# A change to a kernel

A Trainium2 kernel in raw Bass. Each change is traced through the code before it is run; then its result is given, and at the end why.

## The inputs

From the reference program:

~~~python
D_MODEL = 1024
BATCH = 1
SEQ = 256
DEPTH = 1
GRID_W = 64
HEAD_DIM = 64
NA_HEADS = 8
NA_KH_MAX = 8
NA_KW = 16
NA_WIDTH = NA_HEADS * HEAD_DIM
SWA_Q_HEADS = 8
SWA_KV_HEADS = 2
SWA_WINDOW = 128
SWA_BLOCK = 128
SWA_Q_WIDTH = SWA_Q_HEADS * HEAD_DIM
SWA_KV_WIDTH = SWA_KV_HEADS * HEAD_DIM
ROPE_THETA = 500000.0
ROPE_DIM = HEAD_DIM // 4
D_FF = 4 * D_MODEL
IN_WIDTH = 3 * NA_WIDTH + SWA_Q_WIDTH + 2 * SWA_KV_WIDTH + 2 * D_MODEL
IN_SPLITS = [
    NA_WIDTH,
    2 * NA_WIDTH,
    3 * NA_WIDTH,
    3 * NA_WIDTH + SWA_Q_WIDTH,
    3 * NA_WIDTH + SWA_Q_WIDTH + SWA_KV_WIDTH,
    3 * NA_WIDTH + SWA_Q_WIDTH + 2 * SWA_KV_WIDTH,
    3 * NA_WIDTH + SWA_Q_WIDTH + 2 * SWA_KV_WIDTH + D_MODEL,
]
DEEPNORM_ALPHA = (2.0 * DEPTH) ** 0.25
DEEPNORM_BETA = (8.0 * DEPTH) ** -0.25
LN_EPS = 1e-5
MASK_VALUE = -1e30
DEPTH_2 = 2
N_A = DEPTH_2 // 2
N_B = DEPTH_2 - N_A
POOL_WINDOWS = (2, 4, 8, 16)
N_POOL_GROUPS = len(POOL_WINDOWS)
N_KV_HEADS = 4
WINDOW = 128
def setup_inputs(seed=0):
    out = dict(first_inputs(seed))
    for name, value in second_inputs(seed + 1).items():
        if name != "x":
            out[name + "_2"] = value
    return out
def setup_inputs(seed=0):
    import zlib
    import numpy as np
    out = dict(_drawn_inputs(seed))
    spreads = {}
    factors = {'b_in': 6.442,
     'na_rpb': 8.0,
     'swa_sink': 8.0,
     'w_branch_swa': 2.695,
     'b_ff1': 3.956,
     'sinks_2': 3.289,
     'ffn_conv_b_2': 3.724}
    for name, (base, spread) in spreads.items():
        noise = np.random.default_rng([zlib.crc32(name.encode()), seed]).standard_normal(out[name].shape)
        drawn = base * np.exp(spread * noise) if base else spread * noise
        out[name] = __import__('jax').numpy.asarray(drawn.astype(out[name].dtype))
    for name, factor in factors.items():
        out[name] = (out[name] * factor).astype(out[name].dtype)
    return out
~~~

## The kernel

This version passes the check below. Parts that the changes do not touch are left out, as marked.

~~~python
from contextlib import ExitStack
import numpy as np
import concourse.bass as bass
from concourse import mybir
F32 = mybir.dt.float32
F32R = mybir.dt.float32r
BF16 = mybir.dt.bfloat16
I32 = mybir.dt.int32
ALU = mybir.AluOpType
ACT = mybir.ActivationFunctionType
AX_X = mybir.AxisListType.X
P = 128
T = 256
TT = T // P
D = 1024
DC = D // P
# ... lines 17 to 28 left out
MASKED = -1e30
SCALE = float(HD) ** -0.5
POOL_WINDOWS = (2, 4, 8, 16)
BAND0 = P + POOL_WINDOWS[-1]
# ... lines 33 to 38 stand in the diff
U_BRANCH = U_GATE + 8
U_WOUT = U_BRANCH + 4
U_FF = U_WOUT + 4
PAIRS1 = F1 // (2 * P)
U_POOL = U_FF + 2 * PAIRS1
U_GLU0 = U_POOL + 1
PAIRS2 = F2 // (2 * P)
U_KV = U_GLU0 + 3 * PAIRS2
U_Q = U_KV + 2
U_WO = U_Q + 4
U_GLU1 = U_WO + 4
N_UNITS = U_GLU1 + 3 * PAIRS2
SWAPS = {U_BRANCH + 1: U_BRANCH + 2, U_BRANCH + 2: U_BRANCH + 1, U_FF + 2 * PAIRS1 - 4: U_FF + 2 * PAIRS1 - 3, U_FF + 2 * PAIRS1 - 3: U_FF + 2 * PAIRS1 - 4}
# ... lines 52 to 58 stand in the diff
    if j == PAIRS2 - 1:
        return base + 3 * j - 2, base + 3 * j - 1
    return (base + 3 * j - 1, base + 3 * j) if j else (base, base + 1)
def output_tile_units():
    units = list(range(U_QKV, U_BRANCH))
    units += [U_FF] + [U_FF + 1 + 2 * j for j in range(PAIRS1 - 2)] + [U_FF + 2 * PAIRS1 - 4]
    for base in (U_GLU0, U_GLU1):
        units += [n for j in range(PAIRS2) for n in glu_ups(base, j)]
    units += list(range(U_KV, U_WO))
# ... lines 68 to 88 left out
X_LN0, X_O1, X_MIXED, X_LN1, X_POOL, X_FFN0, X_KV, X_Q, X_O2, X_FFN1 = range(10)
# ... lines 90 to 103 left out
    at, out = 0, {}
# ... lines 105 to 125 left out
class Straight:
    def unit(self, n):
        return n
    def landed(self, n):
        return 16 * (n // RING + 1)
    def up(self, q):
# ... lines 132 to 134 left out
class Looped:
    def __init__(self, i, ups, pairs):
        self.i, self.ups, self.pairs = i, ups, pairs
    def unit(self, n):
        return n + 6 * self.i
    def landed(self, n):
        return 16 * (n // RING + 1) + 32 * self.i
    def up(self, q):
# ... lines 143 to 145 left out
STRAIGHT = Straight()
GLU_ROUNDS = (PAIRS2 - 5) // 2
def build(nc, x, w_stream, params, consts, bands, rpb, positions, out):
    ctx = ExitStack()
    with ctx:
        def sb(name, shape, dt=F32):
            return ctx.enter_context(nc.sbuf_tensor(name, shape, dt))
        def sem(name):
            return ctx.enter_context(nc.semaphore(name))
        w32 = [sb(f"w32_{s}", [P, UNIT]) for s in range(RING)]
        w_hi = [sb(f"w_hi{s}", [P, UNIT], F32R) for s in range(RING)]
        w_lo = [sb(f"w_lo{s}", [P, UNIT], F32R) for s in range(RING)]
        x_hi = [sb(f"x_hi{s}", [P, DC, T], F32R) for s in range(2)]
        x_lo = [sb(f"x_lo{s}", [P, DC, T], F32R) for s in range(2)]
        mid = sb("mid", [P, 6, 2, T], F32R)
# ... lines 161 to 214 left out
        tmp_rot = [gates[:, 12:14, :], gates[:, 14:16, :]]
        angle = [scores[0][:, 0:T], scores[0][:, T:2 * T], scores[1][:, 0:T], scores[1][:, T:2 * T]]
        v_tok2 = v_tok[:, :, 0:4 * HD]
        up = [ctx.enter_context(nc.psum_tensor(f"up{b}", [P, 2 * T], F32)) for b in range(RING)]
# ... lines 219 to 231 stand in the diff
        swa_bank = [down[2], down[3], up[1], aux]
        x_landed = [sem(f"x_landed{t}") for t in range(TT)]
        par_landed = sem("par_landed")
        con_landed = sem("con_landed")
        pos_landed = sem("pos_landed")
        bias_landed = sem("bias_landed")
        w_landed = [sem(f"w_landed{s}") for s in range(RING)]
        w_hi_ready = sem("w_hi_ready")
        w_lo_ready = sem("w_lo_ready")
        unit_done = sem("unit_done")
        up_read = sem("up_read")
        x_hi_ready = sem("x_hi_ready")
        x_ready = sem("x_ready")
# ... lines 245 to 254 left out
        dve_chain = sem("dve_chain")
# ... lines 256 to 264 left out
        wout_done = sem("wout_done")
# ... lines 266 to 284 left out
        rot_read = sem("rot_read")
# ... lines 286 to 301 left out
        wo_done = sem("wo_done")
# ... lines 303 to 329 left out
        def hi_ready(fill, c):
            return hi_count[fill] + (c // 2 if fill == X_MIXED else c) + 1
# ... lines 332 to 342 left out
        def _(sp):
            for t in range(TT):
                sp.dma_start(x_tok[:, t, :], x[t * P:(t + 1) * P, :]).then_inc(x_landed[t], 16)
            for n in range(RING):
                sp.dma_start(w32[n][:, :], w_stream[n]).then_inc(w_landed[n], 16)
                if n == 0:
                    sp.dma_start(par[:, :], params).then_inc(par_landed, 16)
            def load_bias(rr):
                at = GRID_ROWS - 3 - rr
                sp.dma_start(bias_na[rr * GRID_W:(rr + 1) * GRID_W, :, :],
# ... lines 353 to 358 stand in the diff
            sp.dma_start(pos_i[:, :], positions.partition_broadcast(P)).then_inc(pos_landed, 16)
            load_bias(0)
            for n in range(RING + 1, 2 * RING + 1):
                load_unit(n)
# ... lines 363 to 366 left out
            for swapped, first_after in STREAM_BREAKS:
                rounds = (swapped - first) // RING
                with sp.Fori(0, rounds) as i:
                    for k in range(RING):
                        s = (first + k) % RING
                        sp.wait_ge(w_lo_ready, first - RING + k + 1 + RING * i)
                        sp.dma_start(w32[s][:, :], w_stream[bass.ds(first + k + RING * i, 1), :, :]
                                     .rearrange("a p n -> p (a n)")).then_inc(w_landed[s], 16)
# ... lines 375 to 378 left out
            for t in range(TT):
                for q in range(2):
                    sp.wait_ge(x_new, 4 * POST.index(FFNPOST1) + 2 * t + q + 1)
                    sp.dma_start(out[t * P:(t + 1) * P, q * HALF:(q + 1) * HALF], tok(res, t, q)).then_inc(out_stored, 16)
            sp.wait_ge(out_stored, 16 * 2 * TT)
        @block.gpsimd
        def _(pool):
# ... lines 386 to 438 left out
            pool.wait_ge(x_ready, DC * X_LN1 + DC)
# ... lines 440 to 448 left out
            def glu_products(rounds, base):
                def product(at, j, j0):
                    pool.wait_ge(gelu_ready, at.pair(j + 1))
                    pool.wait_ge(conv_ready, at.pair(j + 1))
                    if j > j0:
                        pool.wait_ge(mid_ready, PAIRS1 + at.pair(j))
# ... lines 455 to 469 left out
            glu_products(PAIRS2, U_GLU1)
            for t in range(TT):
                inverse_root(FFNPOST1, t)
        @block.scalar
        def _(act):
            chain = Chain(act, act_chain)
# ... lines 476 to 483 stand in the diff
                a.activation(hi_of(n), w32[s][:, :], ACT.Copy).then_inc(w_hi_ready, 1)
            def next_split(at, n):
                if n + RING < N_UNITS:
                    split(at, n + RING)
            split(STRAIGHT, 0)
            act.wait_ge(par_landed, 16)
            for c in range(DC):
                if c % 2 == 0:
                    act.wait_ge(ln0_turned, c // 2 + 1)
                a.activation(x_hi[X_LN0 % 2][:, c, :], turned_chunk(c), ACT.Identity, bias=pcol("ln0_b", c),
                             scale=pcol("ln0_g", c)).then_inc(x_hi_ready, 1)
# ... lines 495 to 505 left out
            for n in range(U_QKV, U_GATE):
# ... lines 507 to 516 left out
                act.wait_ge(unit_done, n + 1)
# ... lines 518 to 533 left out
            def probs_out(h, width):
# ... lines 535 to 537 left out
                a.activation(probs_t[h % 2][:, 0:width], down[2][:, 0:width], ACT.Copy).then_inc(pt_ready, 1)
            def attention_out(h, fill, chunk):
                act.wait_ge(o_done, h + 1)
                bank = down[3] if fill == X_O2 else (down[3], aux)[chunk % 2]
                a.activation(x_hi[fill % 2][:, chunk, :], bank[:, 0:T], ACT.Copy).then_inc(x_hi_ready, 1)
# ... lines 543 to 547 left out
            for p in range(8):
# ... lines 549 to 554 left out
                act.wait_ge(unit_done, n + 1)
# ... lines 556 to 567 left out
            for gr in range(4):
# ... lines 569 to 571 left out
                a.activation(x_hi[X_MIXED % 2][:, 2 * gr:2 * gr + 2, :], raw[:, 2 * gr:2 * gr + 2, :], ACT.Copy,
                             scale=0.5).then_inc(x_hi_ready, 1)
# ... lines 574 to 579 left out
            for c in range(DC):
                if c % 2 == 0:
                    act.wait_ge(x_turned, 4 * TURN_LN1 + c // 2 + 1)
                a.activation(x_hi[X_LN1 % 2][:, c, :], turned_chunk(c), ACT.Identity, bias=pcol("ln1_b", c),
                             scale=pcol("ln1_g", c)).then_inc(x_hi_ready, 1)
            next_split(STRAIGHT, U_WOUT + 3)
            def relu_square(at, n, j):
                s = n % RING
                act.wait_ge(unit_done, at.unit(n + 1))
# ... lines 589 to 594 left out
                act.wait_ge(up_read, at.up(UP_INDEX[n] + 1))
# ... lines 596 to 604 left out
            act.wait_ge(x_ready, DC * X_LN1 + DC)
# ... lines 606 to 627 left out
            for t in range(TT):
# ... lines 629 to 631 left out
                if t == 0:
                    act.wait_ge(band_landed, 16)
                    act.wait_ge(rstd_ready, ROOT[MIXPRE0, 0] + 1)
                    part = band.rearrange("p (g n) -> p g n", g=len(POOL_WINDOWS))[:, :, 0:BAND0]
                    a.activation(part, part, ACT.Copy, scale=stat[:, MIXPRE0, 2:3]).then_inc(band_scaled, 1)
            load_rows(row_b, 4, row_b_landed)
            next_split(STRAIGHT, U_FF + 2 * PAIRS1 - 1)
            for c in range(DC):
                if c % 2 == 0:
                    act.wait_ge(diff_done, c // 2 + 1)
                a.activation(x_hi[X_POOL % 2][:, c, :], diff[c // 2][:, (c % 2) * T:(c % 2 + 1) * T], ACT.Copy,
                             scale=pcol("mix_pre0", c)).then_inc(x_hi_ready, 1)
            for t in range(TT):
                for q in range(2):
                    if 2 * t + q < 3:
                        act.wait_ge(pool_done, 2 * t + q + 1)
                    else:
                        act.wait_ge(unit_done, U_POOL + 1)
                    mean_square(MIXPOST0, t, q, down[2 * t + q][:, :], sq_ready)
            next_split(STRAIGHT, U_POOL)
            def fill(k_post, k_pre, fills):
# ... lines 653 to 657 left out
                for c in range(DC):
                    if c % 2 == 0:
                        act.wait_ge(x_turned, 4 * TURN[k_post] + c // 2 + 1)
                    a.activation(x_hi[which % 2][:, c, :], turned_chunk(c), ACT.Copy, scale=pcol(name, c))\
                        .then_inc(x_hi_ready, 1)
# ... lines 663 to 665 left out
                for name, which in fills[1:]:
                    for c in range(DC):
                        if c % 2 == 0:
                            act.wait_ge(x_ready, DC * fills[0][1] + c + 2)
                        a.activation(x_hi[which % 2][:, c, :], turned_chunk(c), ACT.Copy, scale=pcol(name, c))\
                            .then_inc(x_hi_ready, 1)
            def post_squares(base, n_last, k):
                for t in range(TT):
                    if t:
                        next_split(STRAIGHT, n_last - 1)
                    for q in range(2):
                        if 2 * t + q < 3:
                            act.wait_ge(down_done, DOWN_BASE[base] + 2 * t + q + 1)
                        else:
                            act.wait_ge(unit_done, n_last + 1)
                        mean_square(k, t, q, down[2 * t + q][:, :], sq_ready)
            def glu_pair(at, base, layer, j):
# ... lines 683 to 688 left out
                for kind in range(2):
                    act.wait_ge(up_read, at.up(UP_INDEX[units[kind]] + 1))
                    if layer or j:
                        act.wait_ge(mid_f32, at.pair(first + j))
                    for t in range(2):
                        col = 16 * at.pair(j) + 8 * kind + 4 * t
# ... lines 695 to 708 left out
            def glu(base, layer):
# ... lines 710 to 712 left out
                glu_pair(STRAIGHT, base, layer, 2)
                with act.Fori(0, GLU_ROUNDS) as i:
                    at = Looped(i, 4, 2)
                    glu_pair(at, base, layer, 3)
                    glu_pair(at, base, layer, 4)
                for j in range(3 + 2 * GLU_ROUNDS, PAIRS2):
                    glu_pair(STRAIGHT, base, layer, j)
            fill(MIXPOST0, FFNPRE0, [("ffn_pre0", X_FFN0)])
            load_rows(row_a, 5, row_a_landed)
            glu(U_GLU0, 0)
            post_squares(U_GLU0, U_GLU0 + 3 * PAIRS2 - 1, FFNPOST0)
# ... lines 724 to 729 stand in the diff
                act.wait_ge(unit_done, n + 1)
                a.activation(proj[:, tiles:tiles + 2, :], pair_view(up[n % RING][:, :]), ACT.Copy).then_inc(up_read, 1)
            def exps2(h):
                g = 16 + h
                act.wait_ge(negmax_ready, g + 1)
                act.wait_ge(pt_done, g - 2)
                for t, (lo, hi) in enumerate(spans2):
                    ins = a.activation(probs[g % 3][:, lo:hi], down[h % 2][:, lo:hi], ACT.Exp,
# ... lines 738 to 754 left out
            next_split(STRAIGHT, U_Q + 1)
            for p in range(8):
                if p + 1 < 8:
                    exps2(2 * p + 2)
                probs_out(16 + 2 * p, P + T)
                if p + 1 < 8:
                    exps2(2 * p + 3)
                    sinks2(p + 1)
# ... lines 763 to 776 stand in the diff
            post_squares(U_GLU1, U_GLU1 + 3 * PAIRS2 - 1, FFNPOST1)
        @block.tensor
        def _(pe):
            m = nc.tensor.matmul
            def product(out_ap, w_cols, slot, xh, xl, first, last):
                m(out_ap, w_hi[slot][:, w_cols:w_cols + P], xl, start=first, stop=False, skip_group_check=True)
                m(out_ap, w_hi[slot][:, w_cols:w_cols + P], xh, start=False, stop=False, skip_group_check=True)
                return m(out_ap, w_lo[slot][:, w_cols:w_cols + P], xh, start=False, stop=last, skip_group_check=True)
            def token_product(out_ap, xh, xl, w, slot, first, last):
# ... lines 786 to 791 stand in the diff
                    pe.wait_ge(w_lo_ready, at.unit(n + 1))
                    if reads_before(n):
                        pe.wait_ge(up_read, at.up(reads_before(n)))
                for c in range(DC):
                    if chunks_from is not None and t == 0:
                        pe.wait_ge(x_ready, chunks_from + c + 1)
                    ins = product(up[s][:, t * T:(t + 1) * T], c * UC + t * P, s, x_hi[fill % 2][:, c, :],
                                  x_lo[fill % 2][:, c, :], c == 0, c == DC - 1)
                if t == 1:
# ... lines 801 to 808 stand in the diff
                def term(w, x, c, first, last):
                    for t in range(2):
                        ins = m(up[s][:, t * T:(t + 1) * T], w[:, c * UC + t * P:c * UC + (t + 1) * P], x[:, c, :],
                                start=(first and c == 0 and t == 0), stop=(last and c == DC - 1), skip_group_check=True)
                    return ins
                for c in range(DC):
                    if c % 2 == 0 or fill != X_MIXED:
                        pe.wait_ge(x_hi_ready, hi_ready(fill, c))
                    term(hi_of(n), x_hi[fill % 2], c, True, False)
                    if low == "with":
                        term(lo_of(n), x_hi[fill % 2], c, False, False)
                if low == "second":
                    pe.wait_ge(w_lo_ready, n + 1)
                    for c in range(DC):
                        term(lo_of(n), x_hi[fill % 2], c, False, False)
                for c in range(DC):
                    pe.wait_ge(x_ready, DC * fill + c + 1)
                    ins = term(hi_of(n), x_lo[fill % 2], c, False, low != "last")
                if low == "last":
                    pe.wait_ge(w_lo_ready, n + 1)
                    for c in range(DC):
                        ins = term(lo_of(n), x_hi[fill % 2], c, False, True)
                ins.then_inc(unit_done, 1)
            def unit(at, n, fill, chunks_from=None):
                tile(at, n, 0, fill, chunks_from)
                tile(at, n, 1, fill)
            def last_sums(n, pairs):
                for t in range(TT):
                    for k, (slot, ready) in enumerate(pairs):
                        sl, ts = (n + k) % RING, slice(t * P, (t + 1) * P)
                        pe.wait_ge(mid_ready, ready)
                        pe.wait_ge(w_hi_ready, n + k + 1)
                        for qs in (((0, 1),) if t == 0 else ((0,), (1,))):
                            whole = [(q, c, slice(c * D + q * HALF, c * D + (q + 1) * HALF)) for q in qs for c in range(2)]
                            for q, c, w in whole:
                                m(down[2 * t + q][:, :], mid_lo[slot][:, c, ts], w_hi[sl][:, w], start=False, stop=False,
                                  skip_group_check=True)
                                m(down[2 * t + q][:, :], mid_hi[slot][:, c, ts], w_hi[sl][:, w], start=False, stop=False,
                                  skip_group_check=True)
                            pe.wait_ge(w_lo_ready, n + k + 1)
# ... lines 849 to 853 left out
                        if t == 1:
                            ins.then_inc(unit_done, 1)
            def sum_unit(at, n, j, slots, first):
                s = n % RING
                pe.wait_ge(w_lo_ready, at.unit(n + 1))
# ... lines 859 to 865 left out
                ins.then_inc(unit_done, 1)
            def spread(k):
                pe.wait_ge(rstd_ready, ROOT[k, BOTH] + 1)
                if PRE.index(k):
                    pe.wait_ge(rows_ready, PRE.index(k))
                for t in range(TT):
                    ins = m(aux[:, t * P:(t + 1) * P], stat[:, k, 2 + t:3 + t].to_broadcast([P, P]), ident[:, :],
                            start=True, stop=True, skip_group_check=True)
                ins.then_inc(rows_done, 1)
# ... lines 875 to 912 left out
            def turn_values(first, bank):
                pe.wait_ge(up_read, first // 2 + 1)
                pe.wait_ge(x_ready, DC)
# ... lines 916 to 959 left out
            def attend_pair(h, chunk, fill, v, plan):
                pe.wait_ge(pt_ready, h + 2)
                banks = (down[3],) if fill == X_O2 else (down[3], aux)
                if chunk >= len(banks):
                    pe.wait_ge(x_ready, DC * fill + chunk - len(banks) + 1)
                bank = banks[chunk % len(banks)]
                for k, (kc, src, width, q0) in enumerate(plan):
                    for half in range(2):
                        ins = m(bank[half * HD:(half + 1) * HD, q0:q0 + width], v(half, kc),
                                probs_t[half][:, src:src + width], start=(k == 0), stop=(k == len(plan) - 1),
                                skip_group_check=True)
# ... lines 971 to 975 left out
            def score1(h):
                if h == 0:
                    pe.wait_ge(rot_read, 2)
# ... lines 979 to 984 left out
            def attend1(h):
                if h == 0:
                    pe.wait_ge(v_ready, 3)
                    pe.wait_ge(rot_read, 3)
# ... lines 989 to 993 left out
            def branch_tile(q, o):
                n = U_BRANCH + q
                swa, half = q // 2, q % 2
                if o == 0:
                    pe.wait_ge(w_lo_ready, n + 1)
                    pe.wait_ge(x_ready, DC * X_O1 + 4 * swa + 4)
# ... lines 1000 to 1004 left out
                if o == 3:
                    ins.then_inc(unit_done, 1)
# ... lines 1007 to 1035 left out
                attend1(2 * p)
            pe.wait_ge(up_read, U_BRANCH)
            for q in range(1, 4):
                for o in range(4):
# ... lines 1040 to 1076 stand in the diff
                for q in range(2):
                    pe.wait_ge(ln1_ready, 2 * t + q + 1)
                    turn_half(s_tok, t, q, t == 1)
            first_unit(U_FF, X_LN1)
            def ff_units(at, j):
                if j == 1:
                    first_unit(U_FF + 1, X_LN1, "last")
                else:
                    unit(at, U_FF + 2 * j - 1, X_LN1)
# ... lines 1086 to 1096 left out
            pe.wait_ge(mid_ready, PAIRS1 - 2)
# ... lines 1098 to 1101 left out
            pe.wait_ge(up_read, UP_INDEX[U_GLU0])
            for t in range(TT):
# ... lines 1104 to 1106 left out
                for c in range(DC):
                    gr, col = c // 2, (c % 2) * T
# ... lines 1109 to 1117 left out
            pe.wait_ge(w_lo_ready, n + 1)
            def pool_tile(gr, t):
                for c in range(2):
                    col = gr * 512 + c * UC
                    ins = token_product(down[2 * t + gr // 2][:, (gr % 2) * UC:(gr % 2 + 1) * UC],
                                        x_hi[X_POOL % 2][:, 2 * gr + c, t * P:(t + 1) * P],
                                        x_lo[X_POOL % 2][:, 2 * gr + c, t * P:(t + 1) * P], slice(col, col + UC), n % RING,
                                        c == 0 and gr % 2 == 0, c == 1)
                return ins
            for t in range(TT):
                for gr in range(len(POOL_WINDOWS)):
                    if t == 0:
                        pe.wait_ge(x_ready, DC * X_POOL + 2 * gr + 2)
                    ins = pool_tile(gr, t)
                    if gr % 2 and (t, gr) != (TT - 1, 3):
                        ins.then_inc(pool_done, 1)
# ... lines 1134 to 1172 stand in the diff
                    pe.wait_ge(mid_ready, PAIRS1 + PAIRS2 * layer + at.pair(j))
                    sum_unit(at, base + 3 * j + 1, j - 1, 2, j == 1)
                for j in range(1, 3):
                    units(STRAIGHT, j)
# ... lines 1177 to 1180 left out
                for j in (PAIRS2 - 2, PAIRS2 - 1):
# ... lines 1182 to 1201 left out
            pe.wait_ge(up_read, UP_INDEX[U_KV + 1] + 1)
# ... lines 1203 to 1208 left out
            pe.wait_ge(rot_read, 4)
# ... lines 1210 to 1215 left out
            def score2(h):
# ... lines 1217 to 1223 left out
                for k, (col, t, keys) in enumerate(causal):
                    for half in range(2):
                        rows_ = slice(half * HD, (half + 1) * HD)
                        m(down[half][:, col:col + keys], proj[rows_, 4 + h // 2, t * P:(t + 1) * P],
                          proj[rows_, h // 8, 0:keys], start=(k == 0), stop=False, skip_group_check=True)
                for half in range(2):
                    m(down[half][:, 0:P + T], ident_bf[:, :], mask2_bf[:, :], start=False, stop=True,
                      skip_group_check=True).then_inc(s_done, 1)
            def attend2(h):
                def v(half, kc):
# ... lines 1234 to 1261 stand in the diff
            for p in range(8):
                if p + 1 < 8:
                    score2(2 * p + 2)
                if p == 0:
                    tile(STRAIGHT, U_Q + 2, 1, X_Q)
                    pe.wait_ge(v_ready, 5)
                if p == 1:
                    partners(U_Q + 2, 8)
# ... lines 1270 to 1290 stand in the diff
        @block.vector
        def _(dve):
            v = nc.vector
# ... lines 1294 to 1301 stand in the diff
                if n + RING < N_UNITS:
                    split(at, n + RING)
            stats6 = scores[0][:, 0:24].rearrange("p (t s) -> p t s", t=TT)
            mv = scores[0][:, 32:36].rearrange("p (t s) -> p t s", t=TT)
# ... lines 1306 to 1317 left out
            def lower_affine(name, which):
                before = {X_LN0: 0, X_LN1: DC}[which]
                for c in range(0, DC, 2):
                    dve.wait_ge(x_hi_ready, hi_ready(which, c + 1))
# ... lines 1322 to 1325 left out
                    for k in (c, c + 1):
                        dve.wait_ge(h_ready, before + k + 1)
                        v.tensor_scalar(x_lo[which % 2][:, k, :], h_feat[:, k, :], pcol(name + "_b", k), None, ALU.add)\
                            .then_inc(x_ready, 1)
# ... lines 1330 to 1356 left out
            def rotate(r, bank, tiles, count, cos, sin):
# ... lines 1358 to 1360 left out
                v.tensor_tensor(t_, src, sin.unsqueeze(1).to_broadcast([P, count, T]), ALU.mult).then_inc(rot_read, 1)
                chain.link(v.tensor_tensor(proj[:, tiles:tiles + count, :], proj[:, tiles:tiles + count, :],
                                           cos.unsqueeze(1).to_broadcast([P, count, T]), ALU.mult))
                dve.wait_ge(rot_read, r)
# ... lines 1365 to 1418 left out
            def attention_out(fill, chunk):
                dve.wait_ge(x_hi_ready, hi_count[fill] + chunk + 1)
                bank = down[3] if fill == X_O2 else (down[3], aux)[chunk % 2]
                v.tensor_tensor(x_lo[fill % 2][:, chunk, :], bank[:, 0:T], x_hi[fill % 2][:, chunk, :].bitcast(F32),
                                ALU.subtract).then_inc(x_ready, 1)
# ... lines 1424 to 1451 left out
            def na_gated(half):
                dve.wait_ge(unit_done, U_BRANCH + half + 1)
# ... lines 1454 to 1457 left out
            def mixed(half):
                dve.wait_ge(unit_done, U_BRANCH + 2 + half + 1)
# ... lines 1460 to 1465 left out
                for gr in range(2 * half, 2 * half + 2):
                    dve.wait_ge(x_hi_ready, hi_count[X_MIXED] + gr + 1)
                    v.scalar_tensor_tensor(out=x_lo[X_MIXED % 2][:, 2 * gr:2 * gr + 2, :],
                                           in0=raw[:, 2 * gr:2 * gr + 2, :], scalar=0.5,
                                           in1=x_hi[X_MIXED % 2][:, 2 * gr:2 * gr + 2, :].bitcast(F32),
                                           op0=ALU.mult, op1=ALU.subtract).then_inc(x_ready, 2)
# ... lines 1472 to 1479 left out
            def rows_out(k):
                dve.wait_ge(rows_done, PRE.index(k) + 1)
                v.tensor_copy(rows[k % 2][:, 0:T], aux[:, 0:T]).then_inc(rows_ready, 1)
                dve.wait_ge(rows_ready, PRE.index(k) + 1)
# ... lines 1484 to 1492 left out
            def lower(fills):
                for name, which in fills:
                    for c in range(DC):
                        dve.wait_ge(x_hi_ready, hi_count[which] + (c | 1) + 1)
                        v.scalar_tensor_tensor(out=x_lo[which % 2][:, c, :], in0=turned_chunk(c), scalar=pcol(name, c),
                                               in1=x_hi[which % 2][:, c, :].bitcast(F32), op0=ALU.mult,
                                               op1=ALU.subtract).then_inc(x_ready, 1)
            def sum_moments(t, q, bank):
                chain.link(v.tensor_tensor(tok(s_tok, t, q), bank[:, :], tok(res, t, q), ALU.add))
                return v.bn_stats(moments6[:, t, 6 * q:6 * q + 6], tok(s_tok, t, q))
# ... lines 1503 to 1506 left out
            def normed_ln1(t):
                dve.wait_ge(rstd_ready, ROOT[LN1, t] + 1)
                for q in range(2):
# ... lines 1510 to 1524 stand in the diff
            lower_affine("ln1", X_LN1)
            next_split(STRAIGHT, U_WOUT + 2)
            next_split(STRAIGHT, U_WOUT + 3)
# ... lines 1528 to 1537 left out
            def scale_pool_weights():
                dve.wait_ge(w_landed[U_POOL % RING], STRAIGHT.landed(U_POOL))
# ... lines 1540 to 1542 left out
                v.tensor_tensor(w, w, gain.to_broadcast([P, len(POOL_WINDOWS), 2, UC]), ALU.mult).then_inc(pool_w_scaled, 1)
# ... lines 1544 to 1564 left out
            def scale_later_band():
                dve.wait_ge(rstd_ready, ROOT[MIXPRE0, 1] + 1)
                part = band_parts[:, :, BAND0:BAND_W]
                v.tensor_scalar(part, part, stat[:, MIXPRE0, 3:4], None, ALU.mult).then_inc(band_scaled, 1)
            for t in range(TT):
                for q in range(2):
                    if 2 * t + q < 3:
                        dve.wait_ge(down_done, DOWN_BASE[U_FF] + 2 * t + q + 1)
                    else:
                        dve.wait_ge(unit_done, U_FF + 2 * PAIRS1)
# ... lines 1575 to 1592 left out
            for c in range(DC):
                dve.wait_ge(x_hi_ready, hi_ready(X_POOL, c | 1))
                v.scalar_tensor_tensor(out=x_lo[X_POOL % 2][:, c, :], in0=diff[c // 2][:, (c % 2) * T:(c % 2 + 1) * T],
                                       scalar=pcol("mix_pre0", c), in1=x_hi[X_POOL % 2][:, c, :].bitcast(F32),
                                       op0=ALU.mult, op1=ALU.subtract).then_inc(x_ready, 1)
# ... lines 1598 to 1632 left out
            def glu_pair(at, base, layer, j, k_pre):
# ... lines 1634 to 1636 left out
                for kind in range(2):
                    n = units[kind]
                    dve.wait_ge(unit_done, at.unit(n + 1))
                    v.tensor_tensor(glu_u[kind][:, :, 2:T + 2], pair_view(up[n % RING][:, :]),
                                    twice(rows[k_pre % 2][:, 0:T]), ALU.mult).then_inc(up_read, 1)
# ... lines 1642 to 1648 left out
                    dve.wait_ge(up_read, at.up(UP_INDEX[n] + 1))
                    for tap in (1, 0):
                        for t in range(2):
                            col = 16 * at.pair(j) + 8 * kind + 4 * t
# ... lines 1653 to 1660 left out
                else:
                    dve.wait_ge(gelu_ready, first + j + 1)
                    dve.wait_ge(conv_ready, first + j + 1)
                    dve.wait_ge(mid_ready, PAIRS1 + first + j)
                    v.tensor_tensor(glu_m, glu_g, glu_c[1], ALU.mult).then_inc(mid_f32, 1)
                    dve.wait_ge(mid_f32, first + j + 1)
                dve.wait_ge(mid_hi_ready, PAIRS1 + at.pair(first + j + 1))
                slot = 2 if ends else j % 2
                v.tensor_tensor(mid_lo[slot][:, :, :], glu_m, mid_hi[slot].bitcast(F32), ALU.subtract)\
                    .then_inc(mid_ready, 1)
                if ends:
                    next_split(STRAIGHT, units[1])
# ... lines 1673 to 1685 stand in the diff
                with dve.Fori(0, GLU_ROUNDS) as i:
                    at = Looped(i, 4, 2)
                    chain.enter(i, 4)
                    glu_pair(at, base, layer, 3, k_pre)
                    glu_pair(at, base, layer, 4, k_pre)
                chain.leave(GLU_ROUNDS)
                for j in range(3 + 2 * GLU_ROUNDS, PAIRS2):
                    glu_pair(STRAIGHT, base, layer, j, k_pre)
            glu(U_GLU0, 0, FFNPRE0)
            post_sums(FFNPOST0, down_bank, row_b, 0, (row_b_landed, 32))
            lower([("kv_g", X_KV)])
            dve.wait_ge(w_lo_ready, U_GLU0 + 3 * PAIRS2 + 1)
# ... lines 1698 to 1737 left out
            next_split(STRAIGHT, U_Q)
            totals(0)
            for p in range(8):
                if p + 1 < 8:
                    maxima(2 * p + 2)
                    maxima(2 * p + 3)
                    sinks2(p + 1)
                if p:
# ... lines 1746 to 1759 stand in the diff
    return vec.reshape(-1, P).T
def head_columns(order):
    return np.concatenate([np.arange(h * HD, (h + 1) * HD) for h in order])
def weight_stream(i):
    def columns(w):
        n = w.shape[1] // UC
        return w.reshape(DC, P, n, UC).transpose(2, 1, 0, 3).reshape(n, P, UNIT)
    def row_pairs(w):
        n = w.shape[0] // (2 * P)
        return w.reshape(n, 2, P, D).transpose(0, 2, 1, 3).reshape(n, P, UNIT)
# ... lines 1770 to 1848 left out
    first = rpb.shape[1] // 2 - (GRID_ROWS - 1)
# ... lines 1850 to 1870 left out
~~~

## The check

Each version is built for the chip and then run in the instruction-level simulator with its race detector on. The run must end, and the outputs must be finite and agree with the reference within bounds. A version can fail by a data race, a semaphore race, a deadlock, NaN or inf, wrong values, a read of memory that it has not written, or a refusal by the build. The simulator fills memory that was never written with NaN and refuses most reads of bytes that still belong to an earlier tile. The race detector takes semaphore waits and drains, with what follows from them, as order. Queue order serves between TensorE's matmuls and transposes, except in the row-tile case below; on another engine it does not order a compute instruction's write after an earlier compute instruction's read, whatever the distance. It also counts as data races, when nothing orders them, two engines on one PSUM bank and 32-partition quadrant, reads included; two matmuls from different row tiles of one tiling mode into one bank and quadrant; and two Pool instructions in which different Q7 cores both read or both write the same 16 partitions, the cores being counted from each operand's start partition. A wait on an engine's compute instruction covers its earlier compute instructions. Most reads of SBUF or PSUM bytes last written under another tensor's name are refused, padding included.

## Change 1, to the kernel above

~~~diff
--- before.py
+++ after.py
@@ -33,6 +33,7 @@
 BAND_W = BAND0 + P
 UNIT = 2048
 UC = UNIT // DC
+WIDE = UNIT // 2
 RING = 3
 U_QKV = 0
 U_GATE = U_QKV + 9
@@ -52,7 +53,7 @@
 for _base in (U_GLU0, U_GLU1):
     _at = _base + 3 * (PAIRS2 - 2) + 1
     SWAPS.update({_at: _at + 1, _at + 1: _at + 2, _at + 2: _at})
-STREAM_BREAKS = ((U_BRANCH + 1, U_BRANCH + 3), (U_FF + 2 * PAIRS1 - 4, U_POOL), (U_GLU0 + 3 * PAIRS2 - 5, U_KV), (U_GLU1 + 3 * PAIRS2 - 5, N_UNITS))
+STREAM_BREAKS = ((U_BRANCH + 1, U_FF), (U_FF + 2 * PAIRS1 - 4, U_POOL), (U_GLU0 + 3 * PAIRS2 - 5, U_KV), (U_WO, U_GLU1), (U_GLU1 + 3 * PAIRS2 - 5, N_UNITS))
 def stream_unit(n):
     return SWAPS.get(n, n)
 def glu_ups(base, j):
@@ -219,13 +220,15 @@
         aux = ctx.enter_context(nc.psum_tensor("aux", [P, 2 * T], F32))
         down = [ctx.enter_context(nc.psum_tensor(f"down{b}", [P, 2 * T], F32)) for b in range(4)]
         wo_bank = [[up[U_WO % RING], up[(U_WO + 1) % RING]], [aux, up[(U_WO + 2) % RING]]]
-        far_hi = {U_WO + 3: x_hi[X_Q % 2][:, :, :].rearrange("p c n -> p (c n)"),
-                  U_GLU1: mid[:, 0:4, :, :].rearrange("p s t n -> p (s t n)")}
-        far_lo = {U_WO + 3: x_lo[X_Q % 2][:, :, :].rearrange("p c n -> p (c n)")}
+        far_hi = {U_WO + 2: x_hi[X_Q % 2][:, :, :].rearrange("p c n -> p (c n)")}
+        far_lo = {U_WO + 2: x_lo[X_Q % 2][:, :, :].rearrange("p c n -> p (c n)")}
+        slot_free = {U_WO + 2: U_WO, U_GLU1 + 1: U_WO}
         def hi_of(n):
             return far_hi[n] if n in far_hi else w_hi[n % RING][:, :]
         def lo_of(n):
             return far_lo[n] if n in far_lo else w_lo[n % RING][:, :]
+        def wide(w, c):
+            return w.rearrange("p (h c n) -> p h c n", h=2, c=4)[:, :, c % 4, :]
         diff = [*up, aux]
         wout_bank = [[down[0], up[2]], [down[1], up[0]]]
         na_bank = [down[0], down[1], up[2], up[0]]
@@ -353,6 +356,13 @@
                              rpb[:, :, at * GRID_W:(at + BIAS_ROWS) * GRID_W]).then_inc(bias_landed, 16)
             def load_unit(n):
                 sp.wait_ge(w_lo_ready, n - RING + 1)
+                for first in (U_WOUT, U_WO):
+                    if first <= n < first + 4:
+                        at, part = first + (n - first) % 2 * 2, (n - first) // 2 * WIDE
+                        sp.dma_start(w32[n % RING][:, :].rearrange("p (h n) -> p h n", h=2),
+                                     w_stream[at:at + 2, :, part:part + WIDE].rearrange("h p n -> p h n"))\
+                            .then_inc(w_landed[n % RING], 16)
+                        return
                 sp.dma_start(w32[n % RING][:, :], w_stream[stream_unit(n)]).then_inc(w_landed[n % RING], 16)
             load_unit(RING)
             sp.dma_start(con[:, :], consts).then_inc(con_landed, 16)
@@ -476,8 +486,8 @@
             a = nc.scalar
             def split(at, n):
                 s = n % RING
-                if n in far_hi:
-                    act.wait_ge(unit_done, U_WO)
+                if n in slot_free:
+                    act.wait_ge(unit_done, slot_free[n])
                 elif n >= RING:
                     act.wait_ge(unit_done, at.unit(n - RING + 1))
                 act.wait_ge(w_landed[s], at.landed(n))
@@ -724,6 +734,7 @@
             next_split(STRAIGHT, U_GLU0 + 3 * PAIRS2 - 1)
             fill(FFNPOST0, MIXPRE1, [("kv_g", X_KV), ("mix_pre1", X_Q)])
             spans2 = [(0, P), (P, P + T)]
+            ACT_SPLITS = {0: U_Q + 2, 1: U_Q + 3, 4: U_WO, 5: U_WO + 1, 6: U_WO + 2}
             def sink2(h):
                 return pcol("sink2", h)
             def projected(n, tiles):
@@ -763,14 +774,13 @@
                 if p < 2:
                     projected(U_Q + 2 + p, 8 + 2 * p)
                 probs_out(16 + 2 * p + 1, P + T)
-                if p < 4:
-                    next_split(STRAIGHT, U_Q + 2 + p)
+                if p in ACT_SPLITS:
+                    next_split(STRAIGHT, ACT_SPLITS[p])
                 attention_out(16 + 2 * p + 1, X_O2, p)
             for t in range(TT):
                 for q in range(2):
-                    act.wait_ge(*((wo_done, q + 1) if t == 0 else (unit_done, U_WO + 2 * q + 2)))
+                    act.wait_ge(*((wo_done, q + 1) if t == 0 else (unit_done, U_WO + q + 3)))
                     mean_square(MIXPOST1, t, q, wo_bank[t][q][:, :], sq_ready)
-            next_split(STRAIGHT, U_WO + 2)
             next_split(STRAIGHT, U_WO + 3)
             fill(MIXPOST1, FFNPRE1, [("ffn_pre1", X_FFN1)])
             glu(U_GLU1, 1)
@@ -786,6 +796,10 @@
                 m(out_ap, xl, w_hi[slot][:, w], start=first, stop=False, skip_group_check=True)
                 m(out_ap, xh, w_hi[slot][:, w], start=False, stop=False, skip_group_check=True)
                 return m(out_ap, xh, w_lo[slot][:, w], start=False, stop=last, skip_group_check=True)
+            def wide_product(out_ap, xh, xl, hi, lo, c):
+                m(out_ap, xl, wide(hi, c), start=(c == 0), stop=False, skip_group_check=True)
+                m(out_ap, xh, wide(hi, c), start=False, stop=False, skip_group_check=True)
+                return m(out_ap, xh, wide(lo, c), start=False, stop=(c == DC - 1), skip_group_check=True)
             def tile(at, n, t, fill, chunks_from=None):
                 s = n % RING
                 if t == 0:
@@ -801,8 +815,6 @@
                     ins.then_inc(unit_done, 1)
             def first_unit(n, fill, low="with"):
                 s = n % RING
-                if n in far_hi:
-                    low = "last"
                 pe.wait_ge(*((w_lo_ready, n + 1) if low == "with" else (w_hi_ready, n + 1)))
                 if reads_before(n):
                     pe.wait_ge(up_read, reads_before(n))
@@ -1040,37 +1052,20 @@
                     branch_tile(q, o)
             xm_hi, xm_lo = x_hi[X_MIXED % 2], x_lo[X_MIXED % 2]
             def wout_tile(n, t):
-                s, q, col = n % RING, (n - U_WOUT) // 2, (n % 2 - U_WOUT % 2) % 2 * UC
-                for c in range(DC):
-                    ins = token_product(wout_bank[t][q][:, col:col + UC], xm_hi[:, c, t * P:(t + 1) * P],
-                                        xm_lo[:, c, t * P:(t + 1) * P], slice(c * UC, (c + 1) * UC), s,
-                                        c == 0 and col == 0, c == DC - 1)
+                s, (part, q) = n % RING, divmod(n - U_WOUT, 2)
+                pe.wait_ge(w_lo_ready, n + 1)
+                for c in range(4 * part, 4 * part + 4):
+                    pe.wait_ge(x_ready, DC * X_MIXED + c + 1)
+                    ins = wide_product(wout_bank[t][q][:, :], xm_hi[:, c, t * P:(t + 1) * P], xm_lo[:, c, t * P:(t + 1) * P],
+                                       w_hi[s][:, :], w_lo[s][:, :], c)
                 return ins
-            n = U_WOUT
-            s = n % RING
-            pe.wait_ge(w_lo_ready, n + 1)
-            for c in range(DC):
-                if c % 2 == 0:
-                    pe.wait_ge(x_hi_ready, hi_ready(X_MIXED, c))
-                for t in range(TT):
-                    for w in (w_hi[s], w_lo[s]):
-                        m(wout_bank[t][0][:, 0:UC], xm_hi[:, c, t * P:(t + 1) * P], w[:, c * UC:(c + 1) * UC],
-                          start=(c == 0 and w is w_hi[s]), stop=False, skip_group_check=True)
-            for c in range(DC):
-                pe.wait_ge(x_ready, DC * X_MIXED + c + 1)
-                for t in range(TT):
-                    ins = m(wout_bank[t][0][:, 0:UC], xm_lo[:, c, t * P:(t + 1) * P], w_hi[s][:, c * UC:(c + 1) * UC],
-                            start=False, stop=(c == DC - 1), skip_group_check=True)
-            ins.then_inc(unit_done, 1)
-            pe.wait_ge(w_lo_ready, n + 2)
-            wout_tile(n + 1, 0).then_inc(wout_done, 1)
-            wout_tile(n + 1, 1).then_inc(unit_done, 1)
-            pe.wait_ge(w_lo_ready, n + 3)
-            wout_tile(n + 2, 0)
-            pe.wait_ge(w_lo_ready, n + 4)
-            wout_tile(n + 3, 0).then_inc(wout_done, 1)
-            wout_tile(n + 2, 1).then_inc(unit_done, 1)
-            wout_tile(n + 3, 1).then_inc(unit_done, 1)
+            for n in (U_WOUT, U_WOUT + 1):
+                wout_tile(n, 0)
+                wout_tile(n, 1).then_inc(unit_done, 1)
+            for n in (U_WOUT + 2, U_WOUT + 3):
+                wout_tile(n, 0).then_inc(wout_done, 1)
+            for n in (U_WOUT + 2, U_WOUT + 3):
+                wout_tile(n, 1).then_inc(unit_done, 1)
             for t in range(TT):
                 if t:
                     keep_busy(up[1], 11)
@@ -1134,39 +1129,12 @@
             ins.then_inc(unit_done, 1)
             keep_busy(aux, 13)
             turn_new(MIXPOST0)
-            def first_two(n, fill, k_pre):
-                def term(k, w, x, c, first, last):
-                    for t in range(2):
-                        ins = m(up[(n + k) % RING][:, t * T:(t + 1) * T], w[:, c * UC + t * P:c * UC + (t + 1) * P],
-                                x[:, c, :], start=(first and c == 0 and t == 0), stop=(last and c == DC - 1),
-                                skip_group_check=True)
-                    return ins
-                pe.wait_ge(w_hi_ready, n + 1)
-                for c in range(DC):
-                    pe.wait_ge(x_hi_ready, hi_ready(fill, c))
-                    term(0, hi_of(n), x_hi[fill % 2], c, True, False)
-                for c in range(DC):
-                    pe.wait_ge(x_ready, DC * fill + c + 1)
-                    term(0, hi_of(n), x_lo[fill % 2], c, False, False)
-                pe.wait_ge(w_hi_ready, n + 2)
-                for c in range(DC):
-                    term(1, hi_of(n + 1), x_hi[fill % 2], c, True, False)
-                    term(1, hi_of(n + 1), x_lo[fill % 2], c, False, False)
-                for k in range(2):
-                    pe.wait_ge(w_lo_ready, n + k + 1)
-                    for c in range(DC):
-                        ins = term(k, lo_of(n + k), x_hi[fill % 2], c, False, True)
-                    ins.then_inc(unit_done, 1)
-                    if k == 0:
-                        spread(k_pre)
             def glu(base, fill, k_pre):
                 layer = (U_GLU0, U_GLU1).index(base)
-                if layer:
-                    first_two(base, fill, k_pre)
-                else:
-                    first_unit(base, fill)
-                    spread(k_pre)
-                    unit(STRAIGHT, base + 1, fill)
+                first_unit(base, fill)
+                tile(STRAIGHT, base + 1, 0, fill)
+                spread(k_pre)
+                tile(STRAIGHT, base + 1, 1, fill)
                 def units(at, j):
                     unit(at, base + 3 * j - 1, fill)
                     unit(at, base + 3 * j, fill)
@@ -1234,28 +1202,23 @@
                     kv = 2 * (h // 8) + half
                     return v_tok2[:, kc, kv * HD:(kv + 1) * HD]
                 attend_pair(16 + h, h // 2, X_O2, v, causal_attend)
-            def out_chunk(u, c, tiles=(0, 1)):
-                n = U_WO + u
-                if c == 0:
-                    pe.wait_ge(w_lo_ready, n + 1)
-                    pe.wait_ge(rot_read, (6, 6, 8, 8)[u])
+            def out_chunk(q, c, t):
+                n = U_WO + c // 4 * 2 + q
+                pe.wait_ge(w_lo_ready, n + 1)
+                pe.wait_ge(rot_read, (6, 8)[q])
                 pe.wait_ge(x_ready, DC * X_O2 + c + 1)
-                col, w = (u % 2) * UC, slice(c * UC, (c + 1) * UC)
-                for t in tiles:
-                    out_ap = wo_bank[t][u // 2][:, col:col + UC]
-                    xh, xl = x_hi[X_O2 % 2][:, c, t * P:(t + 1) * P], x_lo[X_O2 % 2][:, c, t * P:(t + 1) * P]
-                    m(out_ap, xl, hi_of(n)[:, w], start=(c == 0 and col == 0), stop=False, skip_group_check=True)
-                    m(out_ap, xh, hi_of(n)[:, w], start=False, stop=False, skip_group_check=True)
-                    ins = m(out_ap, xh, lo_of(n)[:, w], start=False, stop=(c == DC - 1), skip_group_check=True)
-                if c == DC - 1:
-                    if tiles == (1,):
-                        ins.then_inc(unit_done, 1)
-                    elif u % 2:
-                        ins.then_inc(wo_done, 1)
-            out_behind = {1: ((), ((0, 0),), ()), 2: (((1, 0), (0, 1)), ((1, 1),), ()),
-                          3: (((2, 0), (2, 1)), ((0, 2),), ((1, 2),)), 4: (((3, 0), (3, 1), (2, 2)), ((0, 3),), ((1, 3),)),
-                          5: (((3, 2), (2, 3)), ((3, 3), (0, 4)), ((1, 4),)), 6: (((2, 4), (3, 4)), ((0, 5),), ((1, 5),)),
-                          7: (((2, 5), (3, 5)), ((0, 6), (1, 6)), ((2, 6), (3, 6)))}
+                ins = wide_product(wo_bank[t][q][:, :], x_hi[X_O2 % 2][:, c, t * P:(t + 1) * P],
+                                   x_lo[X_O2 % 2][:, c, t * P:(t + 1) * P], hi_of(n), lo_of(n), c)
+                if t == 1 and c % 4 == 3:
+                    ins.then_inc(unit_done, 1)
+                elif c == DC - 1:
+                    ins.then_inc(wo_done, 1)
+            out_behind = {1: ((), ((0, 0, 0),), ()), 2: (((0, 0, 1), (0, 1, 0)), ((0, 1, 1),), ()),
+                          3: (((1, 0, 0), (1, 1, 0)), ((0, 2, 0),), ((0, 2, 1),)),
+                          4: (((1, 0, 1), (1, 1, 1), (1, 2, 0)), ((0, 3, 0),), ((0, 3, 1),)),
+                          5: (((1, 2, 1), (1, 3, 0)), ((1, 3, 1), (0, 4, 0)), ((0, 4, 1),)),
+                          6: (((1, 4, 0), (1, 4, 1)), ((0, 5, 0),), ((0, 5, 1),)),
+                          7: (((1, 5, 0), (1, 5, 1)), ((0, 6, 0), (0, 6, 1)), ((1, 6, 0), (1, 6, 1)))}
             score2(0)
             tile(STRAIGHT, U_Q + 2, 0, X_Q)
             partners(U_Q + 1, 6)
@@ -1270,21 +1233,21 @@
                     tile(STRAIGHT, U_Q + 3, 1, X_Q)
                 if p == 2:
                     partners(U_Q + 3, 10)
-                for u, c in out_behind.get(p, ((), (), ()))[0]:
-                    out_chunk(u, c)
+                for piece in out_behind.get(p, ((), (), ()))[0]:
+                    out_chunk(*piece)
                 turn(16 + 2 * p, causal_turn)
                 if p == 0:
                     pe.wait_ge(rot_read, 5)
                     tile(STRAIGHT, U_Q + 3, 0, X_Q)
-                for u, c in out_behind.get(p, ((), (), ()))[1]:
-                    out_chunk(u, c)
+                for piece in out_behind.get(p, ((), (), ()))[1]:
+                    out_chunk(*piece)
                 turn(16 + 2 * p + 1, causal_turn)
-                for u, c in out_behind.get(p, ((), (), ()))[2]:
-                    out_chunk(u, c)
+                for piece in out_behind.get(p, ((), (), ()))[2]:
+                    out_chunk(*piece)
                 attend2(2 * p)
             for t in range(TT):
-                for u in range(4):
-                    out_chunk(u, DC - 1, (t,))
+                for q in range(2):
+                    out_chunk(q, DC - 1, t)
             keep_busy(down[2], 6)
             turn_new(MIXPOST1)
             glu(U_GLU1, X_FFN1, FFNPRE1)
@@ -1294,8 +1257,6 @@
             chain = Chain(dve, dve_chain)
             def split(at, n):
                 s = n % RING
-                if n in far_hi and n not in far_lo:
-                    dve.wait_ge(unit_done, n - RING + 1)
                 dve.wait_ge(w_hi_ready, at.unit(n + 1))
                 v.tensor_tensor(lo_of(n), w32[s][:, :], hi_of(n).bitcast(F32), ALU.subtract).then_inc(w_lo_ready, 1)
             def next_split(at, n):
@@ -1510,15 +1471,15 @@
                     v.tensor_scalar(tok(s_tok, t, q), tok(s_tok, t, q), moments[:, t, 0:1], stat[:, LN1, 2 + t:3 + t],
                                     ALU.subtract, ALU.mult).then_inc(ln1_ready, 1)
             next_split(STRAIGHT, U_WOUT)
+            next_split(STRAIGHT, U_WOUT + 1)
             dve.wait_ge(base_ready, 1)
             dve.wait_ge(wout_done, 1)
             sum_moments(0, 0, wout_bank[0][0])
-            dve.wait_ge(unit_done, U_WOUT + 2)
-            sum_moments(1, 0, wout_bank[1][0])
-            next_split(STRAIGHT, U_WOUT + 1)
             dve.wait_ge(wout_done, 2)
             layer_variance(LN1, 0, sum_moments(0, 1, wout_bank[0][1]))
             normed_ln1(0)
+            dve.wait_ge(unit_done, U_WOUT + 3)
+            sum_moments(1, 0, wout_bank[1][0])
             dve.wait_ge(unit_done, U_WOUT + 4)
             layer_variance(LN1, 1, sum_moments(1, 1, wout_bank[1][1]))
             normed_ln1(1)
@@ -1673,13 +1634,8 @@
                     next_split(STRAIGHT, units[1] + 1)
             def glu(base, layer, k_pre):
                 variance(k_pre, BOTH, (pre_squared, 4 * PRE.index(k_pre) + 8))
-                if layer:
-                    next_split(STRAIGHT, base - 2)
-                    rows_out(k_pre)
-                    next_split(STRAIGHT, base - 1)
-                else:
-                    next_split(STRAIGHT, base - 1)
-                    rows_out(k_pre)
+                next_split(STRAIGHT, base - 1)
+                rows_out(k_pre)
                 next_split(STRAIGHT, base)
                 for j in range(3):
                     glu_pair(STRAIGHT, base, layer, j, k_pre)
@@ -1746,14 +1702,15 @@
                     attention_out(X_O2, p - 1)
                 if p < 3:
                     rotate(6 + p, up[(U_Q + 1 + p) % RING], 6 + 2 * p, 2, cos2[:, :], sin2[:, :])
-                if p < 4:
+                if p in (0, 1, 2):
                     next_split(STRAIGHT, U_Q + 1 + p)
+                if p in (5, 6, 7):
+                    next_split(STRAIGHT, U_WO + p - 5)
                 if p + 1 < 8:
                     totals(p + 1)
             attention_out(X_O2, 7)
             post_sums(MIXPOST1, wo_bank, row_b, 1, (row_b_landed, 32))
             lower([("ffn_pre1", X_FFN1)])
-            next_split(STRAIGHT, U_WO + 1)
             glu(U_GLU1, 1, FFNPRE1)
             post_sums(FFNPOST1, down_bank, row_a, 0, (row_a_landed, 64))
 def per_partition(vec):
~~~

### Trace

1. Hunks in order.
   - `WIDE` = 1024. `STREAM_BREAKS` gains `(U_WO, U_GLU1)`, and the first break now ends at `U_FF`.
   - `far_hi`/`far_lo` move to `U_WO + 2`, `mid` is dropped, and `slot_free` and `wide` are new.
   - `load_unit` regroups the WOUT and WO weights.
   - The ACT split waits and split schedule change, as do the ACT `unit_done` waits for MIXPOST1.
   - `wide_product` is added, `first_unit` loses a branch, and WOUT is reissued as `wout_tile`.
   - `first_two` goes, and `spread` sits between two tiles.
   - `out_chunk` and `out_behind` are rewritten.
   - The DVE split loses a wait, the LN1 sums are reordered, `glu` is unified, and the DVE splits in the WO phase move.

2. Stream. U_GATE=9, U_BRANCH=17, U_WOUT=21, U_FF=25. The loop from 9 to 18 has 3 rounds, and units 18 to 24 then go straight. U_KV to U_WO is 6 units, two rounds. All grouped units therefore pass through `load_unit`, assuming the unseen remainder lines still call it. There is one DMA of 16 per unit, so `landed` holds.

3. Layout. For n-first = 0, 1, 2, 3, (`at`, `part`) is (first, 0), (first+2, 0), (first, 1024), (first+2, 1024). A source unit is 8 chunks of 256, so half 0 holds c=0..3 of two column units. `wide(w, c)` picks [P, 2, 256] at `c % 4`, which is 512 output columns and one 2 KiB bank. `divmod(n - U_WOUT, 2)` and `U_WO + c // 4 * 2 + q` both give (part, q). Is a 2x256 moving operand into a flat 512 output legal? The skill's TensorE page allows a moving operand of 128x512. The later dims step inside the partition, so only an unseen builder check could object.

4. WO slots. U_WO+2 lives in `x_hi[1]`/`x_lo[1]` (X_Q=7). ACT waits `unit_done` >= U_WO, meaning U_Q+3 is finished, so X_Q has no reader left. U_GLU1+1 takes the `w_hi` slot last used by U_Q+3, under the same wait. U_WO+3 waits U_WO+1 and U_GLU1 waits U_WO+2, both ordinary. DVE follows `w_hi_ready`, which carries the ACT wait, so dropping the extra DVE wait is covered. X_FFN1 (9, also buffer 1) is filled only after ACT has waited `unit_done` U_WO+4.

5. Split order. ACT: p=0 gives U_WO+1, p=1 gives +2, p=4 gives +3, p=5 gives U_GLU1, p=6 gives U_GLU1+1, and then U_GLU1+2. DVE: p=0,1,2 give U_WO..+2, p=5,6,7 give U_WO+3, U_GLU1, U_GLU1+1, and `glu` gives U_GLU1+2. The two sequences agree.

6. Does ACT deadlock at p=4? It waits for (0,3,1), which PE issues before `attend2(8)`. That needs `x_ready` for chunk 3, made by DVE at p=4 from ACT p=3. At p=5 ACT waits for (1,3,1), in the second slot, with chunk 3 and U_WO+1 available. PE first needs U_WO+3 at p=6, and DVE splits it at p=5. No cycle appears.

7. `out_behind` lists each (q, c, t) for c=0..6 exactly once, with c=0 first in every bank, and c=7 follows the loop. `unit_done` rises at (0,3,1), (1,3,1), (0,7,1), (1,7,1), matching `U_WO + q + 3`. `wo_done` rises for t=0, q=0 and 1. The `rot_read` values 6 and 8 match those the old u=0,1 and u=2,3 used for the same banks.

8. `glu`. `tile(base + 1, 0)` needs `w_lo_ready` of base+1, split before `rows_out` in both layers. `spread` follows, and tile 1's start clears only bits of finished columns. No wait cycle.

9. WOUT on PE: unit 21 both tiles, 22 both, then 23 t0, 24 t0, 23 t1, 24 t1. `wout_done` 1 completes `wout_bank[0][0]` and 2 completes `[0][1]`. `unit_done` 24 completes `[1][0]` = `down[1]`, and 25 completes `[1][1]` = `up[0]`. The DVE waits `U_WOUT + 3` and `U_WOUT + 4` agree. The early split of U_FF needs `unit_done` 23, which PE reaches without new DVE results.

10. Who reuses these banks? The DVE order is now `sum_moments(0, 0, ...)`, `sum_moments(0, 1, ...)`, `normed_ln1(0)`, and only then `sum_moments(1, 0, wout_bank[1][0])`, which reads `down[1]`. `normed_ln1(0)` increments `ln1_ready` to 1 and 2. PE then runs `pe.wait_ge(ln1_ready, 2 * t + q + 1)` and `turn_half(s_tok, t, q, t == 1)` for t=0. Formerly the `down[1]` read stood before `normed_ln1(0)`, so `ln1_ready` covered it. Which banks does `turn_half` write?

11. Its lines are left out, but the printed ones narrow it. `turned_chunk(c)` is [P, 256] for eight chunks: four banks. `keep_busy(up[1], 11)` runs between the t=0 and t=1 turns, which excludes `up[1]`. In the passing code `sum_moments(1, 1)` read `up[0]` after `normed_ln1(0)`, which excludes `up[0]` unless an unseen wait guards it. With F1 = 4096, `first_unit(U_GLU1)` writes `up[2]` while the fill still reads turned chunks, which excludes `up[2]`. Four banks remain to be drawn from `aux` and `down[0..3]`, so `down[1]` is among them unless the set is `aux`, `down[0]`, `down[2]`, `down[3]`. The natural set is `down[0..3]`, two chunks each, matching the `c // 2` count of `x_turned`.

12. Following that: after `ln1_ready` reaches 1 or 2, PE transposes t=0 chunks into `down[1]`. DVE meanwhile waits only for `unit_done` 24, long met, and reads `down[1]`. The printed waits do not put that read before the PE write: PE's last wait is `ln1_ready` 2, raised earlier on DVE. The `ln1_ready` 3 wait that would cover it comes only with t=1. The skill's PSUM page calls a TensorE write with a VectorE read on one bank and quadrant a collision, and the hardware does not arbitrate.

13. Remaining check: `sum_moments(1, 0)` leaves its `bn_stats` unlinked, but the later instruction passed to `layer_variance` covers it.

14. Weighing. The weight regrouping, far slots and out-projection schedule close. The unordered pair is the t=0 LN1 turn writing `down[1]` against DVE's delayed read of it. It rests on an unseen bank choice that the printed lines leave little room for. The forecast is a data race with a PSUM bank conflict, met before any wrong value is compared.

Verdict before the run: it fails with a data race (chance of passing: 17 in 100).

### Result

The version failed with a data race.

~~~text
PsumBankConflict: PSUM bank conflict (core 0): PE WRITE(down1) and the earlier DVE READ(down1) both use PSUM bank 5, partitions 0-31, and nothing orders them: the earlier instruction is DVE instruction #180 and engine PE is only synchronized with DVE instructions through #178.
Prior Instruction I-7512 : DVE TensorTensor wait:S[unit_done]>=24 out=[dt.float32@proj_set+1024:[[4608, 128], [1, 512]]] in=[dt.float32@down1_set:[[512, 128], [1, 512]], dt.float32@res_set+1024:[[2048, 128], [1, 512]]] op=AluOpType.add  update:S[dve_chain]++1
Current Instruction I-3456 :  PE Matmult out=[dt.float32@down1_set:[[512, 128], [1, 128]]] in=[dt.float32@ident_set:[[128, 128], [1, 128]], dt.float32@proj_set+256:[[4608, 128], [1, 128]]] start_tensor_calc=True stop_tensor_calc=True is_transpose=True tile_size=(128, 128) tile_position=(0, 0) 
~~~

## Trying a fix

Steps 10 to 12 found it: DVE #180, waiting `unit_done` >= 24, reads `down1` in `sum_moments(1, 0, ...)`, while PE's transpose is ordered only through #178. A repair must put that read before `normed_ln1(0)`, whose `ln1_ready` releases PE; moving it keeps the new PE order.

~~~diff
--- before.py
+++ after.py
@@ -1478,7 +1478,7 @@
             dve.wait_ge(wout_done, 2)
             layer_variance(LN1, 0, sum_moments(0, 1, wout_bank[0][1]))
-            normed_ln1(0)
             dve.wait_ge(unit_done, U_WOUT + 3)
             sum_moments(1, 0, wout_bank[1][0])
+            normed_ln1(0)
             dve.wait_ge(unit_done, U_WOUT + 4)
             layer_variance(LN1, 1, sum_moments(1, 1, wout_bank[1][1]))
~~~

Both `ln1_ready` increments for t=0 now follow the `down1` read, so each wait of the turn covers it. PE reaches `unit_done` 24 without `ln1_ready`, and unit `U_WOUT + 3` is already split, so no wait cycle arises. The sums touch t=1 data only. `layer_variance` is unseen, and the later out-projection and far slots were not reached by the failed run; a second fault there is the main risk. Chance of passing: 84 in 100.

The patched version passed the check.

The run confirms the order of the `down[1]` read before PE's turn; the patched version was not run on a chip. The patch cures the fault. It gives up the overlap of `normed_ln1(0)` with the unit `U_WOUT + 2` matmuls of tile 1. "A repair must put that read before `normed_ln1(0)`" is too strong: making PE wait for `ln1_ready` 3 before the tile 0 turn would also order the pair. No run tested another hunk alone.

## Why change 1 failed

The deciding rule, two engines on one bank and quadrant with nothing ordering them, comes from the message and the Trainium skill's PSUM page. That page has a TensorE write racing a VectorE read raise `PSUM_COLLISION` with wrong data, so a chip would be harmed too when they overlap. The transpose could also overwrite sums not yet read (not run). Before the change the read stood ahead of `normed_ln1(0)`, so `ln1_ready` covered it.

The trace in hindsight. Steps 10 to 12 decided it, and the cause is the real one.

Step 12 is false in one detail: "PE's last wait is `ln1_ready` 2". Source column 256 of `proj_set` lies in half q=0, so the last wait before this write is 2*0+0+1 = 1.

Step 11 rested on left-out lines: `turn_half` and the value of F1 are not printed, and "The natural set is `down[0..3]`" was a guess. The message settles that `down1` is written by the turn. Step 13 leans on the unseen chain, and step 2 on unseen remainder lines; the patched version keeps the late chain link and the stream loops, and nothing was reported there.

Recounted, `unit_done` 24 and the 28 entries of `out_behind` hold.

To carry over. When a PSUM read or write is moved behind the instruction whose semaphore releases another engine, check which banks and quadrants that engine reads or writes next: the wait covers only what was issued up to the increment. Here the PE wait on `ln1_ready` stopped covering the read of `down[1]`.
